# A change to a kernel

A Trainium2 kernel in raw Bass. Each change is traced through the code before it is run; then its result is given, and at the end why.

## The inputs

From the reference program:

~~~python
D_MODEL = 1024
BATCH = 1
SEQ = 256
DEPTH = 2
DEC_BATCH = 8
DEC_SEQ = 1
PAST_LEN = 2048
PAGE_SIZE = 128
N_LAYERS_A = (DEPTH + 1) // 2
N_LAYERS_B = DEPTH // 2
DN_HEADS = 8
DN_DK = 128
DN_DV = 128
DN_QK_W = DN_HEADS * DN_DK
DN_V_W = DN_HEADS * DN_DV
CONV_WIDTH = 4
CONV_CH = 2 * DN_QK_W + DN_V_W
CHUNK = 64
POOL_WINDOWS = (2, 4, 8, 16)
POOL_GROUPS = len(POOL_WINDOWS)
POOL_W = D_MODEL
POOL_GW = POOL_W // POOL_GROUPS
POOL_BUF = max(POOL_WINDOWS) - 1
N_MEM = 256
X_HEADS = 4
X_DH = 128
X_W = X_HEADS * X_DH
D_FF = 2816
N_EXPERTS = 8
TOP_K = 2
D_FF_EXPERT = 3584
A_IN_W = CONV_CH + DN_V_W + 2 * DN_HEADS + X_W
A_MIX_W = DN_V_W + X_W
B_IN_W = POOL_W + X_W
B_MIX_W = POOL_W + X_W
EPS = 1e-6
kernel_name = "hybrid_deltanet_pool_memxattn_decode_step"
_drawn_inputs = setup_inputs
def setup_inputs(seed: int = 0) -> dict:
    key = jax.random.key(seed)
    ks = iter(jax.random.split(key, 40))
    def nrm(shape, scale):
        return jax.random.normal(next(ks), shape, jnp.float32) * scale
    def gain(shape):
        return 1.0 + nrm(shape, 0.1)
    na, nb = N_LAYERS_A, N_LAYERS_B
    return {
        'x_prompt': nrm((BATCH, SEQ, D_MODEL), 1.0),
        'x_sample': nrm((DEC_BATCH, DEC_SEQ, D_MODEL), 1.0),
        'state_dn': nrm((na, DEC_BATCH, DN_HEADS, DN_DK, DN_DV), 0.1),
        'state_dn_conv': nrm((na, DEC_BATCH, CONV_WIDTH - 1, CONV_CH), 1.0),
        'state_pool': nrm((nb, DEC_BATCH, POOL_BUF, POOL_W), 1.0),
        'cache_mem_k': nrm((DEPTH, DEC_BATCH, N_MEM, X_HEADS, X_DH), 1.0),
        'cache_mem_v': nrm((DEPTH, DEC_BATCH, N_MEM, X_HEADS, X_DH), 1.0),
        'mem_prompt': nrm((BATCH, N_MEM, D_MODEL), 1.0),
        'a_norm1': gain((na, D_MODEL)),
        'a_w_in': nrm((na, D_MODEL, A_IN_W), D_MODEL ** -0.5),
        'a_conv_w': nrm((na, CONV_WIDTH, CONV_CH), CONV_WIDTH ** -0.5),
        'a_a_log': jnp.log(jax.random.uniform(next(ks), (na, DN_HEADS), jnp.float32, 1.0, 16.0)),
        'a_dt_bias': -4.0 + nrm((na, DN_HEADS), 0.5),
        'a_o_norm': gain((na, DN_DV)),
        'a_w_out': nrm((na, A_MIX_W, D_MODEL), A_MIX_W ** -0.5),
        'a_norm2': gain((na, D_MODEL)),
        'a_ffn_wi': nrm((na, D_MODEL, 2 * D_FF), D_MODEL ** -0.5),
        'a_ffn_wo': nrm((na, D_FF, D_MODEL), D_FF ** -0.5),
        'b_norm1': gain((nb, D_MODEL)),
        'b_w_in': nrm((nb, D_MODEL, B_IN_W), D_MODEL ** -0.5),
        'b_pool_w': nrm((nb, POOL_GROUPS, POOL_GW, POOL_GW), POOL_GW ** -0.5),
        'b_pool_scale': gain((nb, POOL_W)),
        'b_w_out': nrm((nb, B_MIX_W, D_MODEL), B_MIX_W ** -0.5),
        'b_norm2': gain((nb, D_MODEL)),
        'b_router': nrm((nb, D_MODEL, N_EXPERTS), D_MODEL ** -0.5),
        'b_moe_wi': nrm((nb, N_EXPERTS, D_MODEL, 2 * D_FF_EXPERT), D_MODEL ** -0.5),
        'b_moe_wo': nrm((nb, N_EXPERTS, D_FF_EXPERT, D_MODEL), D_FF_EXPERT ** -0.5),
        'm_norm': gain((DEPTH, D_MODEL)),
        'm_w_k': nrm((DEPTH, D_MODEL, X_W), D_MODEL ** -0.5),
        'm_w_v': nrm((DEPTH, D_MODEL, X_W), D_MODEL ** -0.5),
        'final_norm': gain((D_MODEL,)),
    }
def setup_inputs(seed=0):
    import zlib
    import numpy as np
    out = dict(_drawn_inputs(seed))
    spreads = {}
    factors = {}
    for name, (base, spread) in spreads.items():
        noise = np.random.default_rng([zlib.crc32(name.encode()), seed]).standard_normal(out[name].shape)
        drawn = base * np.exp(spread * noise) if base else spread * noise
        out[name] = __import__('jax').numpy.asarray(drawn.astype(out[name].dtype))
    for name, factor in factors.items():
        out[name] = (out[name] * factor).astype(out[name].dtype)
    return out
~~~

## The kernel

This version passes the check below. Parts that the changes do not touch are left out, as marked.

~~~python
from contextlib import ExitStack
import numpy as np
import concourse.bass as bass
from concourse import mybir
F32 = mybir.dt.float32
F32R = mybir.dt.float32r
I32 = mybir.dt.int32
ALU = mybir.AluOpType
ACT = mybir.ActivationFunctionType
AX = mybir.AxisListType.X
P = 128
D = 1024
KD = D // P
SEQ, NS = 256, 8
# ... lines 15 to 29 left out
E = 8
# ... lines 31 to 33 left out
C = P
ROUNDS = -(-T // C)
# ... lines 36 to 42 left out
WREG = 28672
PERX = 42
NUP, NDOWN = 28, 14
XCH = 2048
XRAW = 7
XSET = 3
# ... lines 49 to 65 left out
AT = {c: n for n, c in enumerate(DENSE)}
WIDTH = {kind: w for kind, _, w, _ in KINDS}
SPLIT = {kind: x for kind, _, _, x in KINDS}
HALVED = [n for n, (kind, _) in enumerate(DENSE) if SPLIT[kind]]
TURN = {n: q for q, n in enumerate(HALVED)}
RUN = {n: ("mkv", "a_in").count(k) or 2 * ("a_out", "wi", "wo", "b_in").count(k) or 3 for n, (k, _) in enumerate(DENSE)}
CHUNKS = {"aout": "a_out", "wo": "wo", "bout": "b_out"}
CIDENT, CTRI, CSTRI, CNEG, CLVL = 0, P, 2 * P, 3 * P, 4 * P
CIOTA = CLVL + NLVL * P
# ... lines 75 to 83 left out
def build(nc, ins, outs):
    ctx = ExitStack()
    with ctx:
        def sb(name, n, dt=F32):
            return ctx.enter_context(nc.sbuf_tensor(name, [P, n], dt))
        def sem(name):
            return ctx.enter_context(nc.semaphore(name))
        consts = sb("consts", CN)
        gains = sb("gains", GN)
        wba = sb("wba", KD * 16)
        router = sb("router", KD * E)
        ones = sb("ones", P)
# ... lines 96 to 102 stand in the diff
        sb("weights", WREG + 32)
        def at(name, off, n, dt):
            return nc.alloc_sbuf_tensor_at(name, [P, n], dt, offset=base + 4 * off)
        ring = at("ring", 0, WREG, F32)
        whi = [at(f"whi{i}", 2 * i * XCH, XCH, F32R) for i in range(XSET)]
        wlo = [at(f"wlo{i}", (2 * i + 1) * XCH, XCH, F32R) for i in range(XSET)]
        assert 2 * XSET * XCH <= ARENA
        draw = [ring[:, i * DCH:(i + 1) * DCH] for i in range(DRAW)]
        dhi = [at(f"dhi{i}", DRAW * DCH + 2 * i * DCH, DCH, F32R) for i in range(DSET)]
        dlo = [at(f"dlo{i}", DRAW * DCH + (2 * i + 1) * DCH, DCH, F32R) for i in range(DSET)]
        raw = at("raw", 2 * XSET * XCH, XRAW * XCH, F32)
        tail = (2 * XSET + XRAW) * XCH
        PP = [ctx.enter_context(nc.psum_tensor(f"PP{i}", [P, 1024], F32)) for i in range(4)]
        def bank(b):
            return PP[b // 2][:, (b % 2) * 512:(b % 2) * 512 + 512]
        ident = consts[:, CIDENT:CIDENT + P]
# ... lines 119 to 121 left out
        iota = consts[:, CIOTA:CIOTA + P]
        h = hbuf[:, :].rearrange("p (k t) -> p k t", k=KD)
        u = ubuf[:, :].rearrange("p (k t) -> p k t", k=KD)
        def cut(buf, at, n):
            return buf[:, at:at + n]
        arena = ARENA
        pre = cut(ring, arena, CT * PRE).rearrange("p (m c) -> p m c", m=CT)
        act = cut(ring, arena + CT * PRE, CT * ACTW).rearrange("p (m c) -> p m c", m=CT)
        z = cut(ring, arena + CT * (PRE + ACTW), H * T).rearrange("p (m c) -> p m c", m=H)
        assert CT * (PRE + ACTW) + H * T <= WREG - ARENA
        state = ring[:, DRAW * DCH:DRAW * DCH + DBH * P]
        assert DBH * P == DSET * 2 * DCH
        memh = [at(f"memh{i}", arena + 4096 * i, 2048, F32R) for i in range(2)]
        meml = [at(f"meml{i}", arena + 4096 * i + 2048, 2048, F32R) for i in range(2)]
        cath = [at("cath0", arena, 12 * T, F32R)]
        catl = [at("catl0", arena + 12 * T, 12 * T, F32R)]
        hidh = at("hidh", arena, FT * T, F32R)
        hidl = at("hidl", arena + FT * T, FT * T, F32R)
        uh = [None, at("uh1", arena + 2 * FT * T, KD * T, F32R)]
        ul = [None, at("ul1", arena + 2 * FT * T + KD * T, KD * T, F32R)]
        assert 2 * FT * T + 2 * KD * T <= WREG - ARENA
# ... lines 143 to 149 left out
        def gat_(name, off, n, dt=F32):
            return nc.alloc_sbuf_tensor_at(name, [P, n], dt, offset=gbase + 4 * off)
        gen = gat_("gen", 0, GEN)
# ... lines 153 to 187 left out
        ktail = [cut(gen, SC + 3072, 1024), cut(ring, 3072, 1024)]
        Sb = cut(gen, SC + 5840, 1024)
        Xb = [cut(ring, arena + 3072, 1024), cut(gen, SC + 6864, 1024)]
        assert 6864 + 1024 <= SCN
# ... lines 192 to 201 left out
        kpad, upad = (cut(ring, arena + 6400 + 128 * i, 128) for i in range(2))
        assert 4096 + 1744 <= 5840 and 6400 + 256 <= CT * PRE
# ... lines 204 to 211 left out
        pst = cut(ring, 20480, 8 * 135)
        assert KD * PCOL == 3192 and 5240 + KD * NS * PW <= 6400 and 7552 + 2 * T <= SCN
        pfix = cut(small, 512, 128)
        xtok = cut(gen, 0, 3 * D).rearrange("p (t c) -> p t c", t=3)
        hTh = gat_("hTh", 3072, KE * C, F32R)
        hTl = gat_("hTl", 3072 + KE * C, KE * C, F32R)
        xsh = gat_("xsh", 10240, KD * C, F32R)
        xsl = gat_("xsl", 11264, KD * C, F32R)
        yslot = cut(gen, 12288, D)
        disp = gat_("disp", 13312, 384, F32R)
        xth = gat_("xth", 3072, 3 * D, F32R)
        xtl = gat_("xtl", 3072 + KE * C, 3 * D, F32R)
        grow2 = cut(gen, 15424, D)
        sqx = [[cut(ubuf, 0, 512), cut(ubuf, 512, 512)], [cut(ubuf, D, 512), cut(ubuf, D + 512, 512)],
               [cut(gen, 9728, 512), cut(gen, 16448, 512)]]
        xrow = cut(gen, 13312, D)
# ... lines 228 to 235 stand in the diff
        rtmp = cut(ring, tail + 32, 3 * E * E)
        rtm2 = cut(ring, tail + 224, 3 * E * E)
        rr = [cut(ring, tail + 416 + 24 * i, 24) for i in range(8)]
        posx = cut(ring, tail + 608, 3)
        cnt8 = cut(ring, tail + 624, 16)
        first, far = (cut(ring, tail + 640 + 24 * i, 24) for i in range(2))
        place = cut(ring, tail + 688, 6)
        share = cut(ring, tail + 696, 6)
        ysum, yroot, yinv = (cut(ring, tail + 704 + 4 * i, 3) for i in range(3))
        place_i = at("place_i", tail + 720, 6, I32)
        idle = [cut(ring, o, 2048) for o in (ARENA + CT * (PRE + ACTW), ARENA + CT * PRE + 2 * H * ACTW, ARENA + 2 * H * PRE)]
        zrow = cut(ring, ARENA + CT * (PRE + ACTW) + H * T, 256)
        assert ARENA + CT * (PRE + ACTW) + H * T + 256 <= WREG and ARENA + 2 * FT * T + 2 * KD * T <= ARENA + CT * (PRE + ACTW) + H * T
        NST = ROUNDS * E
        rows = nc.dram_tensor("slot_rows", ((NST + 1) * P, D), F32).ap()
        step_rows = rows.rearrange("(a p) n -> a p n", p=P)
        gba = cut(small, 0, 48).rearrange("p (t c) -> p t c", t=3)
        gx, gax, ge, gl, gg, gb = (cut(small, 48 + 24 * i, 24).rearrange("p (t c) -> p t c", t=3)
                                   for i in range(6))
        gea = cut(small, 192, 8)
        gd = cut(small, 200, 128)
        cG, cnG, cdl, ceG, ctail, ceGl, cbeG = (cut(small, 328 + 16 * i, 16) for i in range(7))
        sgb = cut(small, 440, 128)
        amx = cut(small, 568, 8)
        anm = cut(small, 576, 8)
        asum = cut(small, 584, 8)
        ars = cut(small, 592, 8)
        tsum, troot, tinv = asum[:, 0:6], amx[:, 0:3], ars[:, 0:3]
# ... lines 264 to 269 stand in the diff
        def s(name):
            if name not in names:
                names[name] = sem(name)
            return names[name]
        block = ctx.enter_context(nc.Block())
# ... lines 275 to 291 left out
        def dense_low(v, n):
            v.wait_ge(s("d_hi"), TURN[n] + 1)
            high, low = halves(n)
            v.tensor_tensor(low, draw[n % DRAW][:, 0:WIDTH[DENSE[n][0]]], high.bitcast(F32), ALU.subtract)\
                .then_inc(s("d_lo"), 1)
        def expert_source(e, c):
            return ins["w_e"][bass.ds(e * PERX + c, 1)].rearrange("a p n -> p (a n)")
        def as_chunk(buf, c):
            return buf.rearrange("p (k n) -> p k n", n=512 if c < NUP else D)
        def raw_of(c):
            return cut(raw, (c % XRAW) * XCH, XCH)
# ... lines 303 to 312 left out
        def _(sp):
            sp.dma_start(memT, ins["mem"].rearrange("p (k t) -> p k t", k=KD)).then_inc(s("mem_loaded"), 16)
            sp.dma_start(gains[:, :], ins["gains"]).then_inc(s("gains_loaded"), 16)
            for n, (kind, i) in enumerate(DENSE):
                if n == 2:
                    sp.dma_start(hbuf[:, :], ins["x"]).then_inc(s("x_loaded"), 16)
                    sp.dma_start(consts[:, :], ins["consts"]).then_inc(s("consts_loaded"), 16)
                    sp.dma_start(router[:, :], ins["router"]).then_inc(s("consts_loaded"), 16)
                    sp.dma_start(wba[:, :], ins["wba"]).then_inc(s("consts_loaded"), 16)
# ... lines 322 to 366 left out
                sp.dma_start(draw[n % DRAW][:, 0:WIDTH[kind]], ins[kind][i]).then_inc(slot_loaded[n % DRAW], 16)
            def load(e, c, before):
                before()
                sp.dma_start(raw_of(c), expert_source(e, c)).then_inc(raw_loaded[c % XRAW], 16)
# ... lines 371 to 377 stand in the diff
            for c in range(PERX + XSET):
                if c == 1:
                    sp.wait_ge(s("att_o"), 4)
                    sp.dma_start(grow2, ins["grow2"]).then_inc(s("consts_loaded"), 16)
                if c == 4:
                    sp.wait_ge(s("bout_mm"), KD)
                    sp.wait_ge(s("outputs_stored"), 32)
                if c == XRAW + XSET:
                    sp.wait_ge(s("xt_tok"), 3)
                    sp.dma_start(gfin, ins["gfin"]).then_inc(s("consts_loaded"), 16)
# ... lines 388 to 401 stand in the diff
                sp.dma_start(outs["y"][t * P:t * P + n], y1[t][0:n, :]).then_inc(s("y_sent"), 16)
            sp.wait_ge(s("kv_stored"), 64)
            sp.wait_ge(s("S_stored"), 16)
            sp.wait_ge(s("state_stored0"), 32)
# ... lines 406 to 409 left out
        def _(pool):
            pool.memset(ones[:, :], 1.0).then_inc(s("ones_set"), 1)
            pool.memset(epsc[:, :], EPS).then_inc(s("ones_set"), 1)
# ... lines 413 to 417 left out
            def store(dst, src):
                pool.dma_start(dst, src).then_inc(s("outputs_stored"), 16)
# ... lines 420 to 431 left out
            for i in range(NST + 1):
# ... lines 433 to 446 left out
            for x in (xth, xtl):
                pool.memset(x[:, 2 * D:3 * D].bitcast(F32), 0.0).then_inc(s("rest_zero"), 1)
            pool.wait_ge(s("rows_zeroed"), 16 * (NST + 1))
            pool.wait_ge(s("xt_tok"), 3)
            pool.wait_ge(s("places"), 1)
            for t in range(3):
                n = P if t < 2 else NS
                for j in range(2):
                    pool.indirect_dma_start(rows, bass.IndirectOffsetOnAxis(place_i[0:n, 3 * j + t:3 * j + t + 1], 0),
                                            xtok[0:n, t, :], None).then_inc(s("rows_written"), 16)
# ... lines 457 to 476 stand in the diff
            def link(ins_):
                own[0] += 1
                ins_.then_inc(s("act_own"), 1)
                a.wait_ge(s("act_own"), own[0])
            def norm(i, src, n, ready, scale, eps_in=epsc, sqb=None, rtb=None):
                sqb = sq if sqb is None else sqb
                rtb = rt if rtb is None else rtb
                for k in range(KD):
                    ready(k)
                    a.activation(sqb[:, k * n:(k + 1) * n], src[:, k, :], ACT.Square).then_inc(s("norm_sq"), 1)
                a.wait_ge(s("norm_ss"), i + 1)
                a.activation(rtb[:, 0:n], bank(0)[:, 0:n], ACT.Sqrt, bias=epsc[:, 0:1], scale=scale)\
# ... lines 489 to 491 left out
            def high(dst, src, n, tiles, ready):
                for k in tiles:
                    ready(k)
                    a.activation(dst[:, k * n:(k + 1) * n], src[:, k, :], ACT.Copy).then_inc(s("m_hi"), 1)
# ... lines 496 to 499 left out
            def root(i, n):
                a.wait_ge(s("norm_ss"), i + 1)
                a.activation(rt[:, 0:n], bank(0)[:, 0:n], ACT.Sqrt, bias=epsc[:, 0:1], scale=1.0 / D).then_inc(s("norm_rt"), 1)
            for k in range(KD):
                a.wait_ge(s("mem_loaded"), 16)
                a.activation(sq[:, k * NM:(k + 1) * NM], memT[:, k, :], ACT.Square).then_inc(s("norm_sq"), 1)
# ... lines 506 to 510 left out
            for g in range(16):
# ... lines 512 to 519 left out
                if g == 3:
                    for k in range(KD):
                        a.wait_ge(s("x_loaded"), 16)
                        a.activation(sq[:, k * T:(k + 1) * T], h[:, k, :], ACT.Square).then_inc(s("norm_sq"), 1)
# ... lines 524 to 553 left out
            def prompt_exp(l, t):
                a.wait_ge(s("att_max"), 3 * l + t + 1)
                for x in range(XH):
                    a.activation(Pr[l][:, t * 1024 + x * NM:t * 1024 + (x + 1) * NM], PP[t][:, x * NM:(x + 1) * NM], ACT.Exp,
                                 bias=anm[:, t * 4 + x:t * 4 + x + 1], scale=P ** -0.5,
                                 accum_out=asum[:, t * 4 + x:t * 4 + x + 1]).then_inc(s("att_exp"), 1)
# ... lines 560 to 563 left out
            def sample_exp(l, src):
                a.wait_ge(s("att_max"), 3 * l + 3)
                a.activation(P32[l], src[:, 0:NM], ACT.Exp, bias=anm[:, 0:1], scale=P ** -0.5,
                             accum_out=asum[:, 0:1]).then_inc(s("att_exp"), 1)
# ... lines 568 to 597 left out
            for t in range(36):
# ... lines 599 to 628 left out
                if 0 <= t - 9 < 2 * H:
# ... lines 630 to 632 left out
                    a.activation(sqq[(t - 9) % 8], act[:, t - 9, :], ACT.Square).then_inc(s("l2_sq"), 1)
                if t == 26:
                    a.wait_ge(s("l2_mm"), 4)
                    a.activation(l2root, bank(3)[:, 0:ACTW], ACT.Sqrt, bias=epsc[:, 0:1]).then_inc(s("head_rt"), 1)
                if t == 33:
                    a.wait_ge(s("coef_dif"), 1)
                    for dst, src in ((ceG, cG), (ctail, cdl), (ceGl, cgt[:, 0:16]), (sgb[:, 0:64], sgt[:, 0:64])):
                        a.activation(dst, src, ACT.Exp).then_inc(s("coef_exp"), 1)
# ... lines 641 to 663 left out
            def squares(c):
                sqv = sq.rearrange("p (k t) -> p k t", t=T)
                a.activation(sqv[:, :, parts[c]], cat[:, 0:H, parts[c]], ACT.Square).then_inc(s("on_sq"), 1)
            def head_root(c):
                a.wait_ge(s("on_mm"), 2 * c + 1)
                a.activation(rt[:, parts[c]], bank((6, 2)[c])[:, 0:parts[c].stop - parts[c].start], ACT.Sqrt,
                             bias=epsc[:, 0:1], scale=1.0 / P).then_inc(s("head_rt"), 1)
# ... lines 671 to 695 left out
            def residual_norm(i, name, last):
                for t in range(KD + 1):
# ... lines 698 to 700 left out
                    if t:
                        a.wait_ge(s("h_new"), (i - 2) * KD + t)
                        a.activation(sq[:, (t - 1) * T:t * T], h[:, t - 1, :], ACT.Square).then_inc(s("norm_sq"), 1)
                a.wait_ge(s("norm_ss"), i + 1)
                a.activation(rt[:, 0:T], bank(0)[:, 0:T], ACT.Sqrt, bias=epsc[:, 0:1], scale=1.0 / D).then_inc(s("norm_rt"), 1)
# ... lines 706 to 772 left out
            def halve(c, st, again=0):
                count = PERX // XRAW * again + c // XRAW + 1 + EARLIER[c % XRAW]
                a.wait_ge(raw_loaded[c % XRAW], st * (16 * PERX // XRAW) + 16 * count)
                q = c + PERX * again - XSET
                if q >= 0:
                    name, n = ("up_mm", NUP) if q < NUP else ("down_mm", NDOWN)
                    a.wait_ge(s(name), st * n + ((q if q < NUP else q - NUP) + 1))
                a.activation(whi[c % XSET][:, :], raw_of(c), ACT.Copy).then_inc(s("w_hi"), 1)
            def token_square(t, part, src):
                n = P if t < 2 else NS
                return a.activation(sqx[t][part][0:n, :], (PP[t] if t < 2 else bank(5))[0:n, src], ACT.Square,
                                    accum_out=tsum[0:n, 3 * part + t:3 * part + t + 1])
            for t in range(KD - DSET):
                next_high(AT["b_out", t])
                if t == 4:
# ... lines 788 to 790 left out
                    a.activation(home[2][0:NS, 0:512], bank(5)[0:NS, :], ACT.Copy).then_inc(s("xt_out"), 1)
# ... lines 792 to 797 left out
            a.activation(troot[:, 0:1], epsc[:, 0:1], ACT.Sqrt)
            a.wait_ge(s("xt_mm"), KD)
            for t in range(2):
                token_square(t, 1, slice(512, D))
            token_square(2, 1, slice(0, 512)).then_inc(s("norm_sq"), 1)
            a.activation(home[2][0:NS, 512:D], bank(5)[0:NS, :], ACT.Copy).then_inc(s("xt_out"), 1)
            a.wait_ge(s("norm_ss"), 5)
            a.activation(troot, tsum[:, 0:3], ACT.Sqrt, bias=epsc[:, 0:1], scale=1.0 / D).then_inc(s("norm_rt"), 1)
# ... lines 806 to 808 left out
            for t in range(3):
                n = P if t < 2 else NS
                a.wait_ge(s("xt_tok"), t + 1)
                a.activation(xth[0:n, t * D:(t + 1) * D], xtok[0:n, t, :], ACT.Copy).then_inc(s("xt_hi"), 1)
            for t in range(2):
                a.activation(home[t], PP[t][:, :], ACT.Copy).then_inc(s("xt_out"), 1)
            def slots(src=PP[1]):
                a.activation(xsh[:, :], src[:, :], ACT.Copy).then_inc(s("xs_hi"), 1)
            a.wait_ge(s("gat_mm"), 1)
            slots(PP[3])
            a.wait_ge(s("gat_mm"), 2)
            a.activation(xsl[:, 512:D], PP[2][:, 512:D], ACT.Copy).then_inc(s("xs_hi"), 1)
# ... lines 821 to 828 stand in the diff
                        f = c // 4 - 1
                        a.wait_ge(s("up_mm"), st * NUP + (4 * f + 2))
                        if f >= 2:
                            a.wait_ge(s("up_h"), st * FCN + (f - 1))
                        a.activation(esil[f % 2], bank(2 * (f % 2))[:, :], ACT.Silu).then_inc(s("up_sil"), 1)
                    if c in TURNED:
# ... lines 835 to 853 stand in the diff
        def _(v):
            own = [0]
            def link(ins_):
                own[0] += 1
                ins_.then_inc(s("dve_own"), 1)
                v.wait_ge(s("dve_own"), own[0])
            m_lo = [0]
            def low(dst, high_, src, n, k):
                m_lo[0] += 1
                v.wait_ge(s("m_hi"), m_lo[0])
                v.tensor_tensor(dst[:, k * n:(k + 1) * n], src[:, k, :], high_[:, k * n:(k + 1) * n].bitcast(F32), ALU.subtract)\
# ... lines 865 to 869 left out
            def norm(i, src, n, dsts, rtb=None, rsb=None, halves_=None):
                rtb = rt if rtb is None else rtb
                rsb = rs if rsb is None else rsb
# ... lines 873 to 877 left out
                for dst, g in dsts:
                    for k in range(KD + 2):
                        if k < KD:
                            v.scalar_tensor_tensor(out=dst[:, k, :], in0=src[:, k, :], scalar=gains[:, g + k:g + k + 1],
                                                   in1=rsb[:, 0:n], op0=ALU.mult, op1=ALU.mult).then_inc(s("norm_u"), 1)
                        if k >= 2 and halves_:
                            low(halves_[1], halves_[0], dst, n, k - 2)
# ... lines 885 to 897 left out
            for i in range(8):
                if i == 3:
                    v.wait_ge(s("consts_loaded"), 48)
# ... lines 901 to 1039 left out
            def first_level(c):
                level_mask(0, c)
                v.wait_ge(s("dl_ml"), c + 1)
                for g in range(2):
                    v.tensor_tensor(heads(Ub[c])[:, 4 * g:4 * g + 4, :], ident.unsqueeze(1).to_broadcast([P, 4, P]),
                                    heads(MLb[c])[:, 4 * g:4 * g + 4, :], ALU.subtract).then_inc(s("dl_um"), 1)
# ... lines 1046 to 1104 left out
            for lv in range(1, NLVL):
# ... lines 1106 to 1115 left out
                for st in range(4):
                    v.wait_ge(s("dl_du"), 4 * (lv - 1) + st + 1)
                    u_half = Ub[st // 2][:, st % 2 * 512:(st % 2 + 1) * 512]
                    v.tensor_tensor(u_half, u_half, bank(st), ALU.subtract).then_inc(s("dl_um"), 1)
# ... lines 1120 to 1140 left out
            v.tensor_tensor(Xb[1], vtok[1], Xb[1], ALU.subtract).then_inc(s("dl_r"), 1)
# ... lines 1142 to 1161 left out
            v.tensor_tensor(Sb, Sb, PP[0][:, :], ALU.add).then_inc(s("S_done"), 1)
            dense_low(v, AT["a_out", 1])
            v.wait_ge(s("S_stored"), 16)
            def residual(name, chunks, banks=range(8)):
                for t in range(KD):
# ... lines 1167 to 1169 left out
                    v.tensor_tensor(h[:, t, :], h[:, t, :], bank(banks[t])[:, 0:T], ALU.add).then_inc(s("h_new"), 1)
# ... lines 1171 to 1173 left out
            for f in range(FT):
# ... lines 1175 to 1182 left out
                v.tensor_tensor(hidl[:, sl], hidf[f % 2], hidh[:, sl].bitcast(F32), ALU.subtract).then_inc(s("hid_lo"), 1)
# ... lines 1184 to 1194 left out
            def pooled(n):
# ... lines 1196 to 1200 left out
                for j in range(g + 1):
                    sh, lo, dst = 1 << j, (2 << j) - 1, pbuf[j % 2]
# ... lines 1203 to 1205 left out
            def pool_less(n, m0, w, own_, frm):
# ... lines 1207 to 1217 left out
                v.tensor_tensor(out[:, :, 0:16], fx, own_[:, :, PW:PW + 16], ALU.subtract).then_inc(s("pool_d"), 1)
# ... lines 1219 to 1225 left out
            def pool_low(n):
                for q in range(2 * n, 2 * n + 2):
# ... lines 1228 to 1230 left out
                    v.scalar_tensor_tensor(out=cat_lb[:, m, :], in0=bank(POOL_BANK[q])[:, 0:T], scalar=gains[:, GPS + m:GPS + m + 1],
                                           in1=cat_hb[:, m, :].bitcast(F32), op0=ALU.mult, op1=ALU.subtract).then_inc(s("m_lo"), 1)
# ... lines 1233 to 1260 left out
            def halve(c, want):
                v.wait_ge(s("w_hi"), want)
                v.tensor_tensor(wlo[c % XSET][:, :], raw_of(c), whi[c % XSET][:, :].bitcast(F32), ALU.subtract)\
                    .then_inc(s("w_lo"), 1)
            v.memset(picked, 0.0)
            v.memset(tsum, 1.0).then_inc(s("zeroed"), 1)
            for t in range(KD):
                v.wait_ge(s("bout_mm"), t + 1)
                v.tensor_tensor(h[:, t, :], h[:, t, :], bank(OUT_BANK[t])[:, 0:T], ALU.add).then_inc(s("h_new"), 1)
# ... lines 1270 to 1283 left out
            v.tensor_tensor(o1, other, mine, ALU.is_gt)
            link(v.tensor_tensor(o2, other, mine, ALU.is_equal))
            link(v.tensor_tensor(o2, o2, tie, ALU.mult))
            link(v.tensor_tensor(o1, o1, o2, ALU.add))
# ... lines 1288 to 1290 left out
            v.tensor_tensor(tsum[:, 0:3], tsum[:, 0:3], tsum[:, 3:6], ALU.add).then_inc(s("norm_ss"), 1)
            v.wait_ge(s("norm_rt"), 5)
            link(v.reciprocal(tinv, troot))
            def token_rows(t):
                n = P if t < 2 else NS
                v.scalar_tensor_tensor(out=xtok[0:n, t, :], in0=PP[t][:, :] if t < 2 else home[2][0:n, :],
                                       scalar=tinv[0:n, t:t + 1], in1=grow2[0:n, :], op0=ALU.mult, op1=ALU.mult)\
                    .then_inc(s("xt_tok"), 1)
            v.wait_ge(s("consts_loaded"), 64)
            token_rows(0)
            v.wait_ge(s("pos_mm"), 1)
            v.wait_ge(s("rt_sub"), 1)
            link(v.tensor_copy(posb, bank(6)[:, 0:4 * E]))
            link(v.tensor_scalar(rr[6], sel, 1e4, -1e4, ALU.mult, ALU.add))
            link(v.tensor_tensor(posx, pos.rearrange("p (t e) -> p t e", t=3)[:, :, 0],
                                 rr[6].rearrange("p (t e) -> p t e", t=3)[:, :, 0], ALU.add))
            for t in range(3):
                v.tensor_scalar(disp[:, t * P:(t + 1) * P], iota, posx[:, t:t + 1], None, ALU.is_equal).then_inc(s("disp"), 1)
            token_rows(1)
            v.wait_ge(s("xt_out"), 2)
            token_rows(2)
            v.wait_ge(s("rest_zero"), 2)
            for t in range(3):
                n, sl = P if t < 2 else NS, slice(t * D, (t + 1) * D)
                v.wait_ge(s("xt_hi"), t + 1)
                v.tensor_tensor(xtl[0:n, sl], xtok[0:n, t, :], xth[0:n, sl].bitcast(F32), ALU.subtract).then_inc(s("xt_lo"), 1)
            v.tensor_copy(cnt8[:, 0:8], posb[:, 3 * E:4 * E])
            link(v.memset(cnt8[:, 9:10], 1.0))
            link(v.reduce_max(cnt8[:, 8:9], cnt8[:, 0:8], AX))
# ... lines 1320 to 1326 stand in the diff
                v.tensor_tensor(xsl[:, :], PP[1][:, :], xsh[:, :].bitcast(F32), ALU.subtract).then_inc(s("xs_lo"), 1)
            v.wait_ge(s("gat_mm"), 2)
            v.tensor_copy(xsl[:, 0:512], PP[2][:, 0:512]).then_inc(s("xs_lo"), 1)
            link(v.reduce_max(mx[:, 0:3], lg, AX))
            link(v.tensor_tensor(rr[1].rearrange("p (t e) -> p t e", t=3), lg, mx[:, 0:3].unsqueeze(2).to_broadcast([P, 3, E]),
                                 ALU.subtract))
# ... lines 1333 to 1337 left out
            link(v.tensor_tensor(by_token(far), by_token(pos), iota[:, 0:E].unsqueeze(1).to_broadcast([P, 3, E]), ALU.add))
            v.tensor_scalar(rr[6], pos, P - 0.5, float((E - 1) * P), ALU.is_gt, ALU.mult)
            v.tensor_scalar(rr[7], pos, 2 * P - 0.5, float((E - 1) * P), ALU.is_gt, ALU.mult)
            link(v.scalar_tensor_tensor(out=by_token(far), in0=iota[:, 0:E].unsqueeze(1).to_broadcast([P, 3, E]),
                                        scalar=float(P - 1), in1=by_token(far), op0=ALU.mult, op1=ALU.add))
            link(v.tensor_tensor(far, far, rr[6], ALU.add))
            link(v.tensor_tensor(far, far, rr[7], ALU.add))
# ... lines 1345 to 1352 left out
            v.reduce_sum(share[:, 0:3], by_token(rr[6]), AX)
            link(v.reduce_sum(place[:, 0:3], by_token(rr[7]), AX))
            link(v.tensor_tensor(first, sel, first, ALU.subtract))
            v.tensor_tensor(rr[6], first, gat, ALU.mult)
            link(v.tensor_tensor(rr[7], first, far, ALU.mult))
            v.reduce_sum(share[:, 3:6], by_token(rr[6]), AX)
            link(v.reduce_sum(place[:, 3:6], by_token(rr[7]), AX))
# ... lines 1360 to 1369 stand in the diff
                        v.wait_ge(s("up_mm"), st * NUP + (4 * f + 4))
                        if f >= 2:
                            v.wait_ge(s("ht_mm"), st * FCN + (f - 1))
                        v.tensor_tensor(hslot[f % 2], esil[f % 2], bank(2 * (f % 2) + 1)[:, :], ALU.mult)\
                            .then_inc(s("up_h"), 1)
                    if c in TURNED:
                        f = TURNED[c]
                        v.wait_ge(s("ht_hi"), st * FCN + (f + 1))
# ... lines 1378 to 1404 stand in the diff
        def _(t_):
            pe = t_
            def norm(i, n, sqb=None):
                sqb = sq if sqb is None else sqb
# ... lines 1409 to 1413 left out
            def split_product(out, lhs, rhs, first, last):
                for i, (l, r) in enumerate(((0, 0), (0, 1), (1, 0))):
                    mm = pe.matmul(out, lhs[l], rhs[r], start=first and i == 0, stop=last and i == 2)
# ... lines 1417 to 1420 left out
            def tile(out, w, col, moving, n, ks, first=True, last=True, ready=None):
                for i, (kw, km) in enumerate(ks):
                    if ready is not None:
                        pe.wait_ge(s("m_lo"), ready(i))
                    mm = split_product(out, [x[:, kw, col:col + P] for x in w],
                                       [x[:, km * n:(km + 1) * n] for x in moving],
                                       first and i == 0, last and i == len(ks) - 1)
# ... lines 1428 to 1453 left out
            pe.wait_ge(s("consts_loaded"), 48)
# ... lines 1455 to 1502 left out
            def turn_out(l, out):
                pe.wait_ge(s("sat_in"), 3 * l + 3)
                pe.transpose(out[:, 0:P], O32[l], ident).then_inc(s("att_o"), 1)
# ... lines 1506 to 1642 left out
            pe.transpose(bank(6)[:, 0:P], kpad, ident).then_inc(s("sd_rows"), 1)
# ... lines 1644 to 1654 left out
            for lv in range(1, NLVL):
# ... lines 1656 to 1664 left out
                if lv == 1:
                    pe.wait_ge(s("sd_row"), 1)
                    pe.transpose(bank(7)[:, 0:P], kqrow, ident).then_inc(s("sd_mm"), 1)
# ... lines 1668 to 1676 left out
                if lv == 1:
                    pe.wait_ge(s("sd_u"), 1)
                    pe.wait_ge(s("sd_row"), 2)
                    pe.transpose(bank(6)[:, 0:P], upad, ident).then_inc(s("sd_rows"), 1)
# ... lines 1681 to 1802 left out
            def routed(k):
                pe.wait_ge(s("h_new"), 2 * KD + max(k + 1, 2))
                if k == 4:
                    pe.wait_ge(s("xt_out"), 1)
# ... lines 1807 to 1871 left out
            pe.matmul(pos, stri, picked, start=False, stop=True).then_inc(s("pos_mm"), 1)
            pe.wait_ge(s("h_new"), 3 * KD)
            pe.wait_ge(s("xt_out"), 2)
            pe.wait_ge(s("w_lo"), 1)
            for _ in range(12):
                pe.matmul(bank(5), whi[0][:, 0:P], wlo[0][:, 0:512], start=True, stop=True)
            pe.wait_ge(s("disp"), 3)
            pe.wait_ge(s("rest_zero"), 2)
            for x, done, out in ((xth, "xt_hi", PP[3]), (xtl, "xt_lo", PP[2])):
                pe.wait_ge(s(done), 3)
                for k in range(KD):
                    for t in range(3):
                        mm = pe.matmul(out[:, k * C:(k + 1) * C], x[:, t * D + k * P:t * D + (k + 1) * P], disp[:, t * P:(t + 1) * P],
                                       start=(t == 0), stop=(t == 2))
                mm.then_inc(s("gat_mm"), 1)
# ... lines 1887 to 1894 stand in the diff
                    w = [as_chunk(x[c % XSET][:, :], c) for x in (whi, wlo)]
                    for k in range(4):
                        kk = (c % 2) * 4 + k
                        mm = split_product(bank(2 * (f % 2) + g), [x[:, kk * C:(kk + 1) * C] for x in (xsh, xsl)],
                                           [x[:, k, :] for x in w], kk == 0, kk == KD - 1)
                    mm.then_inc(s("up_mm"), 1)
                def turn(f):
# ... lines 1902 to 1904 left out
                    for x in range(4):
                        mm = pe.transpose(bank(4 + f % 2)[:, x * C:(x + 1) * C], hslot[f % 2][:, x * P:(x + 1) * P], ident)
                    mm.then_inc(s("ht_mm"), 1)
                pe.wait_ge(s("xs_hi"), st + 2)
                pe.wait_ge(s("xs_lo"), st + 1)
                for c in range(NUP):
                    if c % 4 == 0 and c >= 8:
                        pe.wait_ge(s("up_h"), st * FCN + (c // 4 - 1))
# ... lines 1913 to 1923 stand in the diff
                    pe.wait_ge(s("w_lo"), st * PERX + (c + 1))
                    pe.wait_ge(s("ht_lo"), st * FCN + (j // 2 + 1))
                    w = [as_chunk(x[c % XSET][:, :], c) for x in (whi, wlo)]
                    for k in range(2):
                        kk = 2 * j + k
                        for g in range(2):
                            mm = split_product(bank(6 + g), [x[:, kk * C:(kk + 1) * C] for x in (hTh, hTl)],
                                               [x[:, k, g * 512:(g + 1) * 512] for x in w], kk == 0, kk == KE - 1)
# ... lines 1932 to 1937 stand in the diff
    f = {k: np.asarray(v) for k, v in inputs.items()}
    def fm(x):
        t, d = x.shape
        return x.T.reshape(d // P, P, t).transpose(1, 0, 2).reshape(P, -1)
# ... lines 1942 to 1955 left out
    down = f["b_moe_wo"][0].reshape(E, NDOWN, 2, P, D)
    i = np.arange(P)
    J, I = i[:, None], i[None, :]
# ... lines 1959 to 2014 left out
    st = o["state"].reshape(4, P, 16, P).transpose(0, 2, 1, 3).reshape(1, NS, H, P, P)
# ... lines 2016 to 2018 left out
~~~

## The check

Each version is built for the chip and then run in the instruction-level simulator with its race detector on. The run must end, and the outputs must be finite and agree with the reference within bounds. A version can fail by a data race, a semaphore race, a deadlock, NaN or inf, wrong values, a read of memory that it has not written, or a refusal by the build. The simulator fills memory that was never written with NaN and refuses most reads of bytes that still belong to an earlier tile.

## Change 1, to the kernel above

~~~diff
--- before.py
+++ after.py
@@ -96,7 +96,7 @@
         epsc = sb("epsc", 1)
         pick = sb("pick", 63)
         small = sb("small", 840)
-        nsteps_i = sb("nsteps_i", 1, I32)
+        nsteps_i = sb("nsteps_i", 2, I32)
         hbuf = sb("hbuf", KD * T)
         ubuf = sb("ubuf", KD * T)
         base = (nc.sbuf_base + 63) // 64 * 64
@@ -228,8 +228,14 @@
         home = [cut(hbuf, 0, D), cut(hbuf, D, D), cut(gen, 14400, D)]
         gfin = cut(gen, 15424, D)
         y1 = [cut(gen, D * t, D) for t in range(3)]
-        y2 = [cut(gen, 3072 + D * t, D) for t in range(3)]
-        ysq = cut(gen, 6144, D)
+        y2 = [cut(gen, o, D) for o in (10240, 11264, 13312)]
+        ysq = [cut(gen, o, D) for o in (4096, 5120, 7680)]
+        yth, ytl = gat_("yth", 3072, D, F32R), gat_("ytl", 6656, D, F32R)
+        spread = at("spread", tail + 768, 384, F32R)
+        chosen = cut(ring, tail + 1152, 384)
+        rel, late, share_late = cut(ring, tail + 1536, 6), cut(ring, tail + 1544, 6), cut(ring, tail + 1552, 6)
+        row_late, share_last, base_late = cut(ring, tail + 1560, 3), cut(ring, tail + 1564, 3), cut(ring, tail + 1568, 1)
+        assert tail + 1569 <= WREG
         esil = [cut(ubuf, 512 * i, 512) for i in range(2)]
         hslot = [cut(ubuf, 1024 + 512 * i, 512) for i in range(2)]
         rout = cut(ring, tail, 3 * E)
@@ -264,6 +270,7 @@
         sgt = cut(small, 600, 128)
         cgt = cut(small, 728, 32)
         picked, posb = cut(small, 760, 32), cut(small, 792, 32)
+        idle_word = cut(small, 824, 1)
         raw_loaded = [sem(f"raw_loaded{i}") for i in range(XRAW)]
         slot_loaded = [sem(f"slot_loaded{i}") for i in range(DRAW)]
         names = {}
@@ -371,7 +378,7 @@
             def step(e, after, st):
                 for c in range(XSET, PERX):
                     load(e, c, lambda: sp.wait_ge(s("w_lo"), st * PERX + (c - XRAW + 1)))
-                for c in range(XSET):
+                for c in range(XSET if after is not None else 0):
                     load(after, c, lambda: sp.wait_ge(s("w_lo"), st * PERX + (PERX + c - XRAW + 1)))
             sp.wait_ge(s("pm_mm"), KD)
             sp.wait_ge(s("cache_mm"), 16)
@@ -388,14 +395,16 @@
                 load(c // PERX, c % PERX, lambda: sp.wait_ge(s("w_lo"), c - XRAW + 1) if c >= XRAW else None)
             with sp.Fori(1, E - 1) as e:
                 step(e, e + 1, e)
-            step(E - 1, 0, E - 1)
+            step(E - 1, None, E - 1)
             sp.wait_ge(s("steps_known"), 1)
             n_rounds = sp.value_load(nsteps_i[0:1, 0:1], min_val=1, max_val=ROUNDS)
             with sp.If(n_rounds > 1):
                 with sp.Fori(1, n_rounds) as r:
+                    for c in range(XSET):
+                        load(0, c, lambda: sp.wait_ge(s("w_lo"), r * (E * PERX) + (c - XRAW + 1)))
                     with sp.Fori(0, E - 1) as e:
                         step(e, e + 1, r * E + e)
-                    step(E - 1, 0, r * E + (E - 1))
+                    step(E - 1, None, r * E + (E - 1))
             for t in range(3):
                 n = P if t < 2 else NS
                 sp.wait_ge(s("y_done"), t + 1)
@@ -457,20 +466,22 @@
             pool.wait_ge(s("y_out"), 1)
             pool.dma_start(step_rows[NST], yslot).then_inc(s("y_stored"), 16)
             pool.wait_ge(s("steps_known"), 1)
-            n_rounds = pool.value_load(nsteps_i[0:1, 0:1], min_val=1, max_val=ROUNDS)
+            last_step = pool.value_load(nsteps_i[0:1, 1:2], min_val=E - 1, max_val=NST - 1)
             pool.wait_ge(s("rows_written"), 96)
-            with pool.Fori(0, n_rounds * E) as st:
+            with pool.Fori(0, last_step) as st:
                 pool.wait_ge(s("gat_mm"), st + 2)
                 pool.dma_start(xrow, step_rows[bass.ds(st + 1, 1)].rearrange("a p n -> p (a n)")).then_inc(s("xrow_loaded"), 16)
                 pool.wait_ge(s("y_out"), st + 2)
                 pool.dma_start(step_rows[bass.ds(st, 1)].rearrange("a p n -> p (a n)"), yslot).then_inc(s("y_stored"), 16)
                 pool.wait_ge(s("y_stored"), st * 16 + 32)
-            for t in range(3):
-                n = P if t < 2 else NS
-                for j, dst in enumerate((y1, y2)):
+            pool.wait_ge(s("up_mm"), last_step * NUP + NUP)
+            pool.memset(idle_word, 0.0)
+            for j, dst in enumerate((y1, y2)):
+                for t in range(3):
+                    n = P if t < 2 else NS
                     pool.indirect_dma_start(dst[t][0:n, :], None, rows,
                                             bass.IndirectOffsetOnAxis(place_i[0:n, 3 * j + t:3 * j + t + 1], 0))\
-                        .then_inc(s(f"y_back{t}"), 16)
+                        .then_inc(s("rows_written" if j else f"y_back{t}"), 16)
         @block.scalar
         def _(a):
             own = [0]
@@ -821,8 +832,8 @@
             a.wait_ge(s("rt_sub"), 2)
             a.activation(rr[1], rr[1], ACT.Exp).then_inc(s("gate_exp"), 1)
             a.wait_ge(s("steps_known"), 1)
-            n_rounds = a.value_load(nsteps_i[0:1, 0:1], min_val=1, max_val=ROUNDS)
-            with a.Fori(0, n_rounds * E) as st:
+            last_step = a.value_load(nsteps_i[0:1, 1:2], min_val=E - 1, max_val=NST - 1)
+            def expert(st, last):
                 for c in range(XSET, PERX):
                     halve(c, st)
                     if c % 4 == 0 and c // 4 - 1 < FCN:
@@ -835,19 +846,31 @@
                         f = TURNED[c]
                         a.wait_ge(s("ht_mm"), st * FCN + (f + 1))
                         a.activation(hTh[:, 4 * f * C:4 * (f + 1) * C], bank(4 + f % 2), ACT.Copy).then_inc(s("ht_hi"), 1)
-                    if c == NUP + 3:
+                    if c == NUP + 3 and last:
+                        a.wait_ge(s("pos_mm"), 2)
+                        a.activation(spread[:, :], PP[1][:, 0:384], ACT.Copy).then_inc(s("xt_hi"), 1)
+                    elif c == NUP + 3:
                         a.wait_ge(s("gat_mm"), st + 3)
                         slots()
+                if last:
+                    a.activation(yroot[:, 0:1], epsc[:, 0:1], ACT.Sqrt)
+                    a.wait_ge(s("down_mm"), st * NDOWN + NDOWN)
+                    for g in range(2):
+                        a.activation(yth[:, g * 512:(g + 1) * 512], bank(6 + g), ACT.Copy).then_inc(s("xt_hi"), 1)
+                    return
                 halve(0, st, 1)
                 halve(1, st, 1)
                 a.wait_ge(s("down_mm"), st * NDOWN + NDOWN)
                 a.wait_ge(s("y_stored"), st * 16 + 16)
                 a.activation(yslot, PP[3][:, :], ACT.Copy).then_inc(s("y_out"), 1)
                 halve(2, st, 1)
+            with a.Fori(0, last_step) as st:
+                expert(st, False)
+            expert(last_step, True)
             for t in range(3):
                 n = P if t < 2 else NS
-                a.wait_ge(s("y_sum"), t + 1)
-                link(a.activation(ysq[0:n, :], y1[t][0:n, :], ACT.Square, accum_out=ysum[0:n, t:t + 1]))
+                a.wait_ge(s("y_sum"), 7 + t)
+                link(a.activation(ysq[t][0:n, :], y1[t][0:n, :], ACT.Square, accum_out=ysum[0:n, t:t + 1]))
                 a.activation(yroot[0:n, t:t + 1], ysum[0:n, t:t + 1], ACT.Sqrt, bias=epsc[0:n, 0:1], scale=1.0 / D)\
                     .then_inc(s("norm_rt"), 1)
         @block.vector
@@ -1320,7 +1343,8 @@
             for r in range(1, ROUNDS):
                 link(v.scalar_tensor_tensor(out=cnt8[:, 9:10], in0=cnt8[:, 8:9], scalar=float(r * C), in1=cnt8[:, 9:10],
                                             op0=ALU.is_gt, op1=ALU.add))
-            v.tensor_copy(nsteps_i[:, :], cnt8[:, 9:10]).then_inc(s("steps_known"), 1)
+            v.tensor_copy(nsteps_i[:, 0:1], cnt8[:, 9:10])
+            v.tensor_scalar(nsteps_i[:, 1:2], cnt8[:, 9:10], float(E), -1.0, ALU.mult, ALU.add).then_inc(s("steps_known"), 1)
             halve(2, 3)
             def slots(want):
                 v.wait_ge(s("xs_hi"), want)
@@ -1360,10 +1384,32 @@
             link(v.tensor_scalar(place, place, float(NST * P - 1), None, ALU.min))
             v.tensor_copy(place_i[:, :], place).then_inc(s("places"), 1)
             v.wait_ge(s("steps_known"), 1)
-            n_rounds = v.value_load(nsteps_i[0:1, 0:1], min_val=1, max_val=ROUNDS)
-            with v.Fori(0, n_rounds * E) as st:
+            last_step = v.value_load(nsteps_i[0:1, 1:2], min_val=E - 1, max_val=NST - 1)
+            def last_rows():
+                link(v.tensor_scalar(base_late, cnt8[:, 9:10], -float(E * P), float(P), ALU.mult, ALU.add))
+                link(v.tensor_scalar(rel, place, base_late, None, ALU.add))
+                v.tensor_tensor(row_late, rel[:, 0:3], rel[:, 3:6], ALU.max)
+                link(v.tensor_scalar(late, rel, -0.5, None, ALU.is_gt))
+                link(v.tensor_tensor(share_late, share, late, ALU.mult))
+                v.tensor_tensor(share, share, share_late, ALU.subtract)
+                link(v.tensor_tensor(share_last, share_late[:, 0:3], share_late[:, 3:6], ALU.add))
+                for t in range(3):
+                    v.tensor_scalar(chosen[:, t * P:(t + 1) * P], iota, row_late[:, t:t + 1], None, ALU.is_equal)\
+                        .then_inc(s("disp"), 1)
+            def collect(t, j):
+                n = P if t < 2 else NS
+                if j == 0:
+                    v.wait_ge(s(f"y_back{t}"), 16)
+                else:
+                    v.wait_ge(s("rows_written"), 144)
+                    v.wait_ge(s("y_sum"), t + 1)
+                v.scalar_tensor_tensor(out=y1[t][0:n, :], in0=(y1, y2)[j][t][0:n, :], scalar=share[0:n, 3 * j + t:3 * j + t + 1],
+                                       in1=(home, y1)[j][t][0:n, :], op0=ALU.mult, op1=ALU.add).then_inc(s("y_sum"), 1)
+            def expert(st, last):
                 for c in range(XSET, PERX):
                     halve(c, st * PERX + (c + 1))
+                    if c == 4 and last:
+                        last_rows()
                     if c % 4 == 2 and 0 <= c // 4 - 1 < FCN:
                         f = c // 4 - 1
                         v.wait_ge(s("up_sil"), st * FCN + (f + 1))
@@ -1378,27 +1424,39 @@
                         sl = slice(4 * f * C, 4 * (f + 1) * C)
                         v.tensor_tensor(hTl[:, sl], bank(4 + f % 2), hTh[:, sl].bitcast(F32), ALU.subtract)\
                             .then_inc(s("ht_lo"), 1)
-                    if c == NUP + 3:
+                    if c == NUP + 3 and not last:
                         slots(st + 3)
+                    if last and c in (35, 37, 39):
+                        collect((c - 35) // 2, 0)
+                if last:
+                    for t in range(3):
+                        collect(t, 1)
+                    for g in range(2):
+                        v.wait_ge(s("xt_hi"), g + 5)
+                        v.tensor_tensor(ytl[:, g * 512:(g + 1) * 512], bank(6 + g), yth[:, g * 512:(g + 1) * 512].bitcast(F32),
+                                        ALU.subtract).then_inc(s("xt_lo"), 1)
+                    return
                 for c in range(XSET):
                     halve(c, st * PERX + (PERX + c + 1))
-            def collect(t, n):
-                v.wait_ge(s(f"y_back{t}"), 32)
-                link(v.scalar_tensor_tensor(out=y1[t][0:n, :], in0=y1[t][0:n, :], scalar=share[0:n, t:t + 1],
-                                            in1=home[t][0:n, :], op0=ALU.mult, op1=ALU.add))
-                v.scalar_tensor_tensor(out=y1[t][0:n, :], in0=y2[t][0:n, :], scalar=share[0:n, 3 + t:4 + t],
+            v.wait_ge(s("xt_out"), 4)
+            v.wait_ge(s("consts_loaded"), 80)
+            with v.Fori(0, last_step) as st:
+                expert(st, False)
+            expert(last_step, True)
+            def last_part(t, n):
+                v.wait_ge(s("pos_mm"), t + 3)
+                v.wait_ge(s("y_sum"), 4 + t)
+                v.scalar_tensor_tensor(out=y1[t][0:n, :], in0=PP[t][0:n, :], scalar=share_last[0:n, t:t + 1],
                                        in1=y1[t][0:n, :], op0=ALU.mult, op1=ALU.add).then_inc(s("y_sum"), 1)
             def final(t, n):
                 v.wait_ge(s("norm_rt"), 6 + t)
                 link(v.reciprocal(yinv[0:n, t:t + 1], yroot[0:n, t:t + 1]))
                 v.scalar_tensor_tensor(out=y1[t][0:n, :], in0=y1[t][0:n, :], scalar=yinv[0:n, t:t + 1],
                                        in1=gfin[0:n, :], op0=ALU.mult, op1=ALU.mult).then_inc(s("y_done"), 1)
-            v.wait_ge(s("xt_out"), 4)
-            v.wait_ge(s("consts_loaded"), 80)
-            collect(0, P)
-            collect(1, P)
+            last_part(0, P)
+            last_part(1, P)
             final(0, P)
-            collect(2, NS)
+            last_part(2, NS)
             final(1, P)
             final(2, NS)
         @block.tensor
@@ -1887,8 +1945,8 @@
             pe.wait_ge(s("xt_out"), 4)
             pe.wait_ge(s("xt_tok"), 2)
             pe.wait_ge(s("steps_known"), 1)
-            n_rounds = pe.value_load(nsteps_i[0:1, 0:1], min_val=1, max_val=ROUNDS)
-            with pe.Fori(0, n_rounds * E) as st:
+            last_step = pe.value_load(nsteps_i[0:1, 1:2], min_val=E - 1, max_val=NST - 1)
+            def expert(st, last):
                 def up(c):
                     f, g = c // 4, c // 2 % 2
                     pe.wait_ge(s("w_lo"), st * PERX + (c + 1))
@@ -1913,11 +1971,17 @@
                     up(c)
                     if c % 4 == 3 and c > 3:
                         turn(c // 4 - 1)
-                pe.wait_ge(s("xrow_loaded"), st * 16 + 16)
                 pe.wait_ge(s("up_h"), st * FCN + (FCN - 1))
-                for k in range(KD):
-                    mm = pe.transpose(PP[1][:, k * C:(k + 1) * C], xrow[:, k * P:(k + 1) * P], ident)
-                mm.then_inc(s("gat_mm"), 1)
+                if last:
+                    pe.wait_ge(s("disp"), 6)
+                    for t in range(3):
+                        mm = pe.transpose(PP[1][:, t * P:(t + 1) * P], chosen[:, t * P:(t + 1) * P], ident)
+                    mm.then_inc(s("pos_mm"), 1)
+                else:
+                    pe.wait_ge(s("xrow_loaded"), st * 16 + 16)
+                    for k in range(KD):
+                        mm = pe.transpose(PP[1][:, k * C:(k + 1) * C], xrow[:, k * P:(k + 1) * P], ident)
+                    mm.then_inc(s("gat_mm"), 1)
                 pe.wait_ge(s("y_out"), st + 1)
                 for j in range(NDOWN):
                     c = NUP + j
@@ -1932,6 +1996,19 @@
                     mm.then_inc(s("down_mm"), 1)
                     if j == 2:
                         turn(FCN - 1)
+            with pe.Fori(0, last_step) as st:
+                expert(st, False)
+            expert(last_step, True)
+            pe.wait_ge(s("xt_hi"), 4)
+            for t in range(3):
+                n = P if t < 2 else NS
+                for g in range(2):
+                    for x, done, had in ((yth, "xt_hi", 5), (ytl, "xt_lo", 4)):
+                        if t == 0:
+                            pe.wait_ge(s(done), g + had)
+                        mm = pe.matmul(PP[t][0:n, g * 512:(g + 1) * 512], spread[:, t * P:t * P + n], x[:, g * 512:(g + 1) * 512],
+                                       start=(done == "xt_hi"), stop=(done == "xt_lo"))
+                mm.then_inc(s("pos_mm"), 1)
 def kernel(**inputs):
     import concourse.bacc as bacc
     from concourse.bass_utils import run_bass_kernel_spmd
~~~

### Trace

1. Hunks, in order.
- `nsteps_i` gets 2 words.
- `y2` moves to gen 10240/11264/13312; `ysq` becomes three buffers; `yth` and `ytl` are added at gen 3072 and 6656, `spread`, `chosen` and small vectors at tail+768..1569; `idle_word` is small 824.
- SP no longer prefetches after expert 7; each extra round loads its own chunks 0..2.
- Pool, ACT, DVE and PE loop to `last_step` and then run `expert(last_step, True)`. Gathers come earlier, the j=1 ones on `rows_written`.
- The last expert's output stays on chip: `chosen` is transposed to `spread`, and PE multiplies it with `yth`/`ytl` into PP[0..2].
- `collect` is split, `last_part` is new, and the `xt_out` 4 and `consts_loaded` 80 waits move before the loop.

2. Step count. `cnt8[:, 9:10]` is the round count n (1..3), linked before use. `nsteps_i[:, 1:2]` = 8n-1 = 7, 15 or 23, inside `min_val=E - 1, max_val=NST - 1` (ROUNDS=3, NST=24). The increment sits on the second of two DVE instructions. VectorE is strict FIFO, and `v.memset(picked...)` followed by `v.memset(tsum...)` with the only increment uses the same cover. SP's read of word 0 is thus behind it.

3. Weight stream. Does any `halve` wait for a chunk nobody loads? Expert 7 of the last round halves only c=3..41, which `step(E - 1, None, ...)` loads. With n=2, expert 7 of round 0 runs as `expert(st, False)`, and `halve(0, st, 1)` needs the next chunk 0. SP loads it at r=1, after `w_lo` ≥ 336+c-6, the count of the chunk 7 positions earlier in that slot. For c=0 that is 330, met without the new chunk. No cycle.

4. Output slots. `y_out` starts at 1 and each non-last expert adds one. The last expert's PE wait is `last_step+1`, exactly the total. Pool iteration st loads row st+1, at most last_step, waits `gat_mm` st+2 and `y_out` st+2, and stores to row st. Its final `y_stored` wait, 16·last_step+16, is the full total, so the gathers read landed rows.

5. Reused semaphores.
- `xt_hi`: 3, then `spread` 4, `yth` 5 and 6. PE waits 4 and g+5, DVE g+5.
- `xt_lo`: 3, then 4 and 5; PE waits g+4.
- `pos_mm`: 1, 2, then 3..5; ACT waits 2, DVE t+3.
- `disp`: 3, then 6.
- `rows_written`: 96 is waited on Pool before any gather is issued; then 144, the full sum of three.
- `y_sum`: 1..3, 4..6, 7..9; waits t+1, 4+t, 7+t.

Could different increments meet one of these waits? Each engine semaphore has one producer in order, and the DMA wait at 144 needs all three gathers. None is ambiguous.

6. Gather destinations. `y2[0]`, `y2[1]` lie on `xsh`/`xsl`, which the last up matmuls read. Pool waits `up_mm` at `last_step * NUP + NUP`, all 28 of the last expert. `y2[2]` (13312..14336) lies on `xrow`, last read by transposes earlier in PE order; `home[2]` starts at 14400. `y1` lies on `xtok`, whose scatters were awaited at `rows_written` 96 and whose splits fed `gat_mm`. `yslot` (12288..13312) meets none of them.

7. hT reuse. With KE=28, `hTh` is 3072..6656 and `hTl` 6656..10240. `yth` (3072..4096) is written after `down_mm` at the final count, so every read of hT is done. `ytl` (6656..7680) follows `xt_hi` 5. The `ysq` buffers, 4096..6144 and 7680..8704, are disjoint from both and come after `y_sum` 7. Closed.

8. Ring tail. tail = 13·2048 = 26624; the end is 28193 ≤ 28672, past `place_i` (tail+726) and outside `raw`. Could `zrow` or `uh1` cover these words? ARENA's value is not printed, so overlap is possible. `zrow`'s readers are ordered first: Pool waits `rows_zeroed` before the scatters, then come `xrow_loaded`, `gat_mm`, `xs_hi`, and DVE's `slots(st + 3)`, which precedes `last_rows`. `uh1` belongs to the dense phase, finished before routing.

9. Index arithmetic. `far` gives row 128e + pos + 896r, which is step·128 + slot. `base_late` = 128-1024n = -128·last_step. So `rel` is ≥ 0 exactly for rows of the last step, and the max picks the slot; a token's two experts differ, so at most one is late. `share_late` is removed from `share`, so the stale row gathered (the token's own x, finite) is multiplied by 0. `row_late` is unlinked, but several linked DVE instructions stand before `chosen` reads it. `share` is likewise followed by the linked `share_last`.

10. Product. `chosen` is [token, slot]; each 128-block transposed is `spread` [slot, token], 0/1 and exact in F32R. `PP[t]` becomes Σ over slots of spread·(hi+lo) in [token, D], the layout of `home` and `y1`. Each half is its own bank with one start and one stop.

11. PSUM banks. The transposes use bank 2 after `up_h` 6 of the expert, so f=5 in banks 2,3 is consumed; f=6 uses banks 0,1. The final matmuls into PP[0] follow down's `ht_lo` 7 wait, and DVE issues that after `up_h` 7. PP[2]'s banks 4,5 are released by the same `ht_lo`. PP[1] needs ACT's read of it, closed by `pe.wait_ge(s("xt_hi"), 4)`. Banks 6,7: DVE reads bank 6+g only after ACT's increment for g. DVE's `last_part(0)` in banks 0,1 runs beside PE writing banks 2,3. No shared bank.

12. Does DVE's stop on `y_back` at c=35 starve PE? Pool needs all ups, which need chunks ≤ 27 and `up_h` through f=5, done by DVE at c=26. f=6's `up_h` comes at c=30. PE's `disp` 6 comes from `last_rows` at c=4. ACT's `pos_mm` 2 at c=31 follows only up work. No cycle.

13. Moved waits. `consts_loaded` 80 includes `gfin`, which SP issues at c=10; chunk 9's load before it needs `w_lo` 3, supplied by `halve(2, 3)` ahead of DVE's wait, and `xt_tok` 3 is earlier. `xt_out` 4 is issued by ACT before its loop. Neither can hang.

14. Legality. Pool's `memset(idle_word)` is SBUF, past `posb`'s end at 824 and below 840. `last_part` has one PSUM tensor input. `tensor_scalar` into int32 writes SBUF. `base_late` is a [P,1] scalar. Waits on expressions of `last_step` resemble those on `r` and `st`. Some lines of `turn` are left out, but the verdict does not need them.

15. Weighing. No fault was found. The riskiest new access is the gather into `y2[0]`/`y2[1]` over live `xsh`/`xsl`, closed by Pool's `up_mm` wait; next is the reuse of PP[1], closed by `xt_hi` 4. The forecast is a pass, with remaining doubt over unseen lines and the builder's handling of the register waits.

Verdict before the run: it passes the check (chance of passing: 82 in 100).

### Result

The version passed the check.

## Why change 1 passed

A near version failed with a semaphore race:

~~~text
SemaphoreRace: DVE (I-5062) waits for semaphore $153 y_back0 >= 16, which can be met by Pool (I-1611) (incremented it to 16) and also by Pool (I-1620) (incremented it to 32): on hardware the wait may pass after either.
~~~

From that version to this one (the hunks that bear on the fault; 10 others are left out):

~~~diff
--- before.py
+++ after.py
@@ -482,5 +482,5 @@
                     pool.indirect_dma_start(dst[t][0:n, :], None, rows,
                                             bass.IndirectOffsetOnAxis(place_i[0:n, 3 * j + t:3 * j + t + 1], 0))\
-                        .then_inc(s(f"y_back{t}"), 16)
+                        .then_inc(s("rows_written" if j else f"y_back{t}"), 16)
         @block.scalar
         def _(a):
@@ -1398,6 +1399,8 @@
             def collect(t, j):
                 n = P if t < 2 else NS
-                v.wait_ge(s(f"y_back{t}"), 16 * (j + 1))
-                if j == 1:
+                if j == 0:
+                    v.wait_ge(s(f"y_back{t}"), 16)
+                else:
+                    v.wait_ge(s("rows_written"), 144)
                     v.wait_ge(s("y_sum"), t + 1)
                 v.scalar_tensor_tensor(out=y1[t][0:n, :], in0=(y1, y2)[j][t][0:n, :], scalar=share[0:n, 3 * j + t:3 * j + t + 1],
~~~

The easiest place to break was the DVE's `y_back` wait. Pool issues all six gathers without waiting between them, the j=0 three first. In the near version both gathers of a token tile raised `y_back{t}`, and `collect` waited for `16 * (j + 1)`. Its message says that `y_back0 >= 16` could be met by I-1611 (to 16) and also by I-1620 (to 32), likely the two gathers of t=0. The rule behind the message: an increment that a wait does not count must be ordered after that wait or after the increments that it counts, and nothing ordered the second gather of a tile after the first or after the wait. The Trainium skill's DMA page supports it: with two DMAs in flight on one semaphore, a later one's early engine completions can fill the count.

Here `.then_inc(s("rows_written" if j else f"y_back{t}"), 16)` leaves each `y_back{t}` one increment, so 16 is its full total. The j=1 gathers share a semaphore, but `pool.wait_ge(s("rows_written"), 96)` closes the six scatters before any gather is issued, and `v.wait_ge(s("rows_written"), 144)` asks for 96 + 3·16, the full total. No part of it can stand for one gather.

The destination reuse is kept by `pool.wait_ge(s("up_mm"), last_step * NUP + NUP)`: `y2[0]` and `y2[1]` lie on `xsh` and `xsl`. How the chip behaves is not run.

The trace in hindsight. The forecast was right. Step 5 decided it with "the full sum of three" for `rows_written`, but its list omits `y_back{t}`, the semaphore at fault in the near version; that each now has a single increment was not argued.

Step 12: "up_h through f=5" is too high; the last printed up wait, at c=24, asks `up_h` 5, that is f=4. "follows only up work" is false: the `pos_mm` 2 transposes also wait for `up_h` FCN-1 = 6 and `disp` 6, both DVE work. No cycle results.

Step 1 is wrong about Pool: it loops to `last_step` but has no `expert(last_step, True)`; after the loop it waits for `up_mm` and issues the gathers. Step 8 did not need ARENA, which is not printed: it took an overlap as possible and argued the order of the accesses. Step 11 rested on TURNED's order, not printed; step 4 took `y_out`'s first increment as given. The pass settles the doubt over register waits for the build and simulator only.

To carry over. When DMAs are reissued so that several are in flight on one semaphore, list every increment of it and check that each increment a wait does not count is ordered after that wait or after the increments that it counts.
